# A change to a kernel

A Trainium2 kernel in raw Bass. Each change is traced through the code before it is run; then its result is given, and at the end why.

## The inputs

From the reference program:

~~~python
D_MODEL = 1024
BATCH = 1
SEQ = 256
DEPTH = 1
POOL_GROUPS = 4
POOL_WINDOWS = (2, 4, 8, 16)
POOL_GROUP_W = 128
POOL_W = POOL_GROUPS * POOL_GROUP_W
POOL_OUT_GROUP_W = D_MODEL // POOL_GROUPS
ATTN_HEADS = 16
HEAD_DIM = 64
ATTN_W = ATTN_HEADS * HEAD_DIM
Q_BLOCK = 128
N_BRANCH = 2
IN_W = POOL_W + 3 * ATTN_W + ATTN_HEADS + N_BRANCH * D_MODEL
PEER_HEADS = 8
N_KEYS = 128
N_EXPERTS = N_KEYS * N_KEYS
PEER_HALF = 128
PEER_KEY_DIM = 2 * PEER_HALF
PEER_TOPK = 16
TOK_CHUNK = 128
N_MOD = 6
EPS = 1e-6
NEG_INF = -1e30
DEPTH_2 = 2
N_A_LAYERS = DEPTH_2 // 2
N_B_LAYERS = DEPTH_2 - N_A_LAYERS
D_FF = 2816
RWKV_HEAD = 64
RWKV_HEADS = D_MODEL // RWKV_HEAD
LORA_DECAY = 64
LORA_AAA = 64
LORA_GATE = 160
RWKV_LN_EPS = 64e-5
N_SHIFT_MIX = 6
DIFF_HEAD = 64
DIFF_HEADS = D_MODEL // (2 * DIFF_HEAD)
DIFF_V_HEAD = 2 * DIFF_HEAD
NORM_EPS = 1e-6
SUBLN_EPS = 1e-5
_drawn_inputs = setup_inputs
def setup_inputs(seed=0):
    out = dict(first_inputs(seed))
    for name, value in second_inputs(seed + 1).items():
        if name != "x":
            out[name + "_2"] = value
    return out
def setup_inputs(seed=0):
    import zlib
    import numpy as np
    out = dict(_drawn_inputs(seed))
    spreads = {}
    factors = {'norm1_g': 3.675,
     'pool_scale': 4.824,
     'norm2_g': 8.656,
     'ffn_norm_2': 3.25,
     'mix_norm_2': 4.357,
     'rwkv_w1_2': 7.176,
     'rwkv_w2_2': 6.918,
     'rwkv_a0_2': 4.648,
     'rwkv_k_k_2': 64.0,
     'rwkv_k_a_2': 8.0,
     'rwkv_ln_g_2': 64.0,
     'rwkv_ln_b_2': 64.0,
     'kv_norm_2': 44.414,
     'k_norm_2': 52.389,
     'diff_q_norm_2': 64.0,
     'diff_subln_2': 64.0,
     'diff_lambda_2': 3.587}
    for name, (base, spread) in spreads.items():
        noise = np.random.default_rng([zlib.crc32(name.encode()), seed]).standard_normal(out[name].shape)
        drawn = base * np.exp(spread * noise) if base else spread * noise
        out[name] = __import__('jax').numpy.asarray(drawn.astype(out[name].dtype))
    for name, factor in factors.items():
        out[name] = (out[name] * factor).astype(out[name].dtype)
    return out
~~~

## The kernel

This version passes the check below. Parts that the changes do not touch are left out, as marked.

~~~python
import math
from contextlib import ExitStack
import concourse.bass as bass
from concourse import mybir
F32 = mybir.dt.float32
F32R = mybir.dt.float32r
U32 = mybir.dt.uint32
I32 = mybir.dt.int32
ALU = mybir.AluOpType
ACT = mybir.ActivationFunctionType
AXX = mybir.AxisListType.X
P = 128
D = 1024
T = 256
KT = D // P
TT = T // P
WRING = 3
SLOTW = 2048
CW = SLOTW // KT
EPS = 1e-6
NEG = -1e30
HEADS, DH = 16, 64
PEER_HEADS, TOPK, NKEYS = 8, 16, 128
# ... lines 24 to 34 left out
BASE, NSLOTS = {}, 0
# ... lines 36 to 49 left out
        self.engine, self.done, self.count = engine, done, 0
# ... lines 51 to 53 left out
    def wait(self):
        if self.count:
            self.engine.wait_ge(self.done, self.count)
def build_program(nc, A, out):
    ctx = ExitStack()
    with ctx:
# ... lines 60 to 62 left out
        def S(name):
            if name not in sems:
                sems[name] = ctx.enter_context(nc.semaphore(name))
            return sems[name]
        w_raw = [sb(f"w_raw{i}", [P, SLOTW]) for i in range(WRING)]
        w_hi = [sb(f"w_hi{i}", [P, SLOTW], F32R) for i in range(WRING)]
        w_lo = [sb(f"w_lo{i}", [P, SLOTW], F32R) for i in range(WRING)]
        x = sb("x", [P, TT, D])
        hf = sb("hf", [P, KT, T])
# ... lines 72 to 75 left out
        big = sb("big", [P, 8 * SLOTW])
        aux = sb("aux", [P, 6400])
        ident = sb("ident", [P, P])
        ones = sb("ones", [P, T])
        amask = sb("amask", [P, 384])
        wkv_masks = sb("wkv_masks", [P, 5, P])
# ... lines 82 to 86 left out
        small = sb("small", [P, 256])
        stat = sb("stat", [P, 24])
        w_f = sb("w_f", [P, KT, HEADS])
        bank = [ctx.enter_context(nc.psum_tensor(f"bank{i}", [P, 512], F32)) for i in range(8)]
        def bigs(i, count=1):
            return big[:, i * SLOTW:(i + count) * SLOTW]
# ... lines 93 to 107 left out
        low16, low_far, up16, up_strict, up_incl = (wkv_masks[:, i, 0:DH] for i in range(5))
        ident64 = wkv_masks[:, 0, DH:P]
# ... lines 110 to 221 left out
            def o(n, i, r):
                load_slot(sp, n, r, w_out[:, bass.ds(i * 2, 2), :])
# ... lines 224 to 267 left out
        def fresh_products(pe, b, wh, wl, hi, lo, mode, ready, late_low=None):
# ... lines 269 to 291 left out
        def project(pe, n, hi, lo, mode, ready=None):
# ... lines 293 to 449 left out
        def load_root(act):
            act.activation(root_probe, eps_column, ACT.Sqrt)
# ... lines 452 to 801 left out
        dve_order = []
# ... lines 803 to 924 left out
        def block1_pe(pe):
# ... lines 926 to 980 left out
            def values(p):
                pe.wait_ge(S("att_pT"), 2 * p + 2)
                if p >= 2:
                    pe.wait_ge(S("att_out"), p - 1)
                for qt, j, kt in ((0, 0, 0), (1, 1, 0), (1, 2, 1)):
                    for e in range(2):
                        h, ch = 2 * p + e, slice(DH * e, DH * (e + 1))
                        mm = pe.matmul(bank[6 + p % 2][ch, qt * P:(qt + 1) * P], vtok[:, kt, h * DH:(h + 1) * DH],
                                       att_pT[:, h % 4, j * P:(j + 1) * P], start=(kt == 0), stop=(kt == qt))
                mm.then_inc(S("att_pv"), 1)
# ... lines 991 to 1032 left out
        def block1_act(act, hi):
# ... lines 1034 to 1044 left out
            def exps(h):
# ... lines 1046 to 1048 left out
                for qt in range(TT):
                    keys = slice(P * qt, P * qt + P * (qt + 1))
# ... lines 1051 to 1171 left out
        def pool_windows(dve, o):
# ... lines 1173 to 1177 left out
            for level in range(4):
                shift, dst = 1 << level, win[:, level % 2, :, :]
# ... lines 1180 to 1266 left out
        def peer_pe(pe):
# ... lines 1268 to 1293 left out
            def query_piece(n, piece):
# ... lines 1295 to 1300 left out
                part, pair = divmod(piece, KT // 2)
# ... lines 1302 to 1307 left out
            for i in range(STEPS):
                unit, at = divmod(i, TOPK)
# ... lines 1310 to 1331 left out
        def peer_act(act, hi):
# ... lines 1333 to 1364 left out
            for i in range(STEPS):
                unit, at = divmod(i, TOPK)
# ... lines 1367 to 1477 left out
        def peer_dve(dve, lo, o):
# ... lines 1479 to 1520 left out
            def fold_masks():
                dve.wait_ge(S("masks"), 1)
                o(dve.tensor_copy(wkv_masks[DH:P, :, 0:DH], wkv_masks[DH:P, :, DH:P]))
# ... lines 1524 to 1529 stand in the diff
                dve.wait_ge(S("peer_x"), tt + 1)
                o(dve.tensor_tensor(v_out[:, tt, :], x[:, tt, :], final_gain, ALU.mult))
# ... lines 1532 to 1544 left out
            for i in range(STEPS):
                unit, at = divmod(i, TOPK)
# ... lines 1547 to 1572 left out
        RKV = BASE["rkv"]
# ... lines 1574 to 1577 left out
        rT, kkT, keyT, vT, sig, aT = fm(bigs(3)), fm(bigs(1)), fm(bigs(4)), fm(bigs(5)), fm(bigs(6)), fm(bigs(7))
        scratch, kk_squares, growth = fm(bigs(2)), fm(aux[:, 0:SLOTW]), fm(aux[:, 2 * SLOTW:3 * SLOTW])
# ... lines 1580 to 1582 left out
        lw2, la2 = aux[0:LORA, 2304:3328], aux[LORA:2 * LORA, 2304:3328]
        lg2 = [aux[:, 3328:4352], aux[:, 4352:5376]]
        mid_w, mid_a = amask[0:LORA, 0:T], amask[LORA:2 * LORA, 0:T]
        mid_g = [big[:, 5 * SLOTW:5 * SLOTW + T], big[:, 5 * SLOTW + T:5 * SLOTW + 2 * T]]
# ... lines 1587 to 1649 stand in the diff
                      head_rows[:, :]):
                o(pool.memset(m, 1.0))
# ... lines 1652 to 1672 left out
            pool.affine_select(out=half_ones[:, :], in_=half_ones[:, :], compare_op=ALU.is_ge, fill=0.0, base=DH - 1,
                               pattern=[[DH, 2]], channel_multiplier=-1).then_inc(S("masks"), 1)
# ... lines 1675 to 1720 left out
        def rwkv_pe(pe):
            pe.wait_ge(S("square_sum"), 2)
            for k in (0, 1, 4, 5, 6, 7):
                if k >= 4 and k % 2 == 0:
                    pe.wait_ge(S("mix_squares"), 4 * ROOTS.index(3) + k // 2 + 1)
# ... lines 1726 to 1761 left out
            for j in range(4):
                project(pe, RKV + 8 + j, hh, hl, "F", fresh(pe, "mix_hi", 5, 2, "mix_v") if j == 0 else None)
                if j == 0:
                    pe.wait_ge(S("masks"), 1)
# ... lines 1766 to 1768 left out
                    head_spread_pe(pe, 0)
            def turn_values(c, ks):
# ... lines 1771 to 1778 stand in the diff
            for c in (2, 3):
                turn_values(c, range(KT - 2))
            pe.wait_ge(S(f"proj_free{fourth}"), (projection_number(RKV + 12) + 1 - fourth) // 2)
# ... lines 1782 to 1787 left out
            for kp in range(4):
                for k in (2 * kp, 2 * kp + 1):
                    for g in range(2):
                        ch = slice(g * DH, (g + 1) * DH)
                        mm = pe.matmul(bank[4 + kp][ch, (k % 2) * T:(k % 2 + 1) * T], ones[ch, 0:DH], scratch[ch, k, :],
                                       start=True, stop=True)
                mm.then_inc(S("bonus_sum"), 1)
# ... lines 1795 to 1801 stand in the diff
                for k in range(KT):
                    for g in range(2):
                        ch, to, col0 = HALF[1 - g], HALF[g], (k % 2) * T + c * CHUNK
# ... lines 1805 to 1807 left out
                    if c == CHUNKS - 1 and k % 2:
                        mm.then_inc(S("mix_turned"), 1)
            keep_warm(pe, 7)
# ... lines 1811 to 1987 stand in the diff
            dve.wait_ge(S("y_square"), c + 1)
            return dve.tensor_reduce(y_columns(y_stat, c), y_chunk(bigs(2), c), AXX, ALU.add)
# ... lines 1990 to 2026 stand in the diff
            for kp in range(4):
# ... lines 2028 to 2031 left out
            def mix_hi(i, position):
                act.wait_ge(S("mixed"), position - 1)
                act.wait_ge(S("slot_done"), RKV + 4 * i)
                act.activation(hh[:, :, :], mixed[(position - 1) % 2], ACT.Copy).then_inc(S("mix_hi"), 1)
# ... lines 2036 to 2049 left out
            for j in range(4):
                hi.upto(RKV + j + 2)
                b, free = evac_ready(act, RKV + j)
                act.activation(rT[:, 2 * j:2 * j + 2, :], b[:, :], ACT.Copy).then_inc(free, 1)
# ... lines 2054 to 2056 left out
            act.activation(mid_a, bank[3][LORA:2 * LORA, 0:T], ACT.Copy).then_inc(S("lora_act"), 1)
# ... lines 2058 to 2076 left out
            for j in range(4):
                hi.upto(RKV + 4 + j + 2)
                if j == 3:
                    act.wait_ge(S("mixed"), 5)
                    act.wait_ge(S("slot_done"), RKV + 8)
# ... lines 2082 to 2102 left out
            act.activation(growth, hf[:, :, :], ACT.Exp, scale=DECAY).then_inc(S("decays"), 1)
            act.wait_ge(S("decays"), 1)
            act.activation(carry, carry, ACT.Exp, scale=-DECAY)
            act.activation(hf[:, :, :], hf[:, :, :], ACT.Exp, scale=-DECAY).then_inc(S("decays"), 1)
            act.activation(sig, sig, ACT.Exp, scale=-DECAY).then_inc(S("decays"), 1)
            def values_out(j):
                b, free = evac_ready(act, RKV + 8 + j)
                act.activation(vT[:, 2 * j:2 * j + 2, :], b[:, :], ACT.Copy).then_inc(free, 1)
# ... lines 2111 to 2117 left out
            act.wait_ge(S("w_lo"), RKV + 13)
            for i, c in enumerate((2, 3, 0, 1)):
# ... lines 2120 to 2125 stand in the diff
            for kp in range(4):
                act.wait_ge(S("mix_turned"), kp + 1)
# ... lines 2128 to 2131 left out
            for kp in range(4):
                act.wait_ge(S("mix_scaled"), kp + 1)
                act.activation(hh[:, 2 * kp:2 * kp + 2, :], scratch[:, 2 * kp:2 * kp + 2, :], ACT.Copy)\
# ... lines 2135 to 2140 stand in the diff
                for k in (2 * kp, 2 * kp + 1):
                    v = dve.scalar_tensor_tensor(out=hf[:, k, :], in0=xf[:, k, :], scalar=col("mix0", k), in1=rms_row,
# ... lines 2143 to 2155 left out
            def mix(position, m):
                to = mixed_g if position == 4 else mixed[(position - 1) % 2]
# ... lines 2158 to 2217 left out
            lo.upto(RKV + 11)
            head_scale_dve(dve, 0, kkT, 1.0)
            lo.upto(RKV + 12)
            dve.wait_ge(S("head_normed"), 4)
            o(dve.tensor_tensor(aT, aT, kkT, ALU.mult))
            dve.wait_ge(S("decays"), 1)
            dve.tensor_tensor(keyT, keyT, growth, ALU.mult).then_inc(S("wkv_in"), 1)
            o.wait()
            dve.tensor_tensor(aT, aT, growth, ALU.mult).then_inc(S("wkv_in"), 1)
            dve.wait_ge(S("decays"), 2)
            dve.wait_ge(S("bonus_rk"), 1)
            dve.tensor_tensor(rT, rT, hf[:, :, :], ALU.mult).then_inc(S("wkv_in"), 1)
            dve.wait_ge(S("decays"), 3)
            dve.scalar_tensor_tensor(out=kkT, in0=kkT, scalar=-1.0, in1=sig, op0=ALU.mult, op1=ALU.mult)\
               .then_inc(S("wkv_in"), 1)
            lo.upto(RKV + 13)
            dve.wait_ge(S("v_turned"), CHUNKS)
            for kp in range(4):
                dve.wait_ge(S("bonus_sum"), kp + 1)
                part = vT[:, 2 * kp:2 * kp + 2, :]
                dve.tensor_tensor(part, part, bank[4 + kp][:, :], ALU.mult).then_inc(S("bonus_v"), 1)
# ... lines 2239 to 2245 stand in the diff
            dve.wait_ge(S("y_root"), 1)
            o(dve.reciprocal(y_stat, y_stat))
# ... lines 2248 to 2262 left out
        KV, DQ = BASE["kv"], BASE["diff_q"]
# ... lines 2264 to 2272 left out
        def head_squares_act(act, values, squares, j):
            act.wait_ge(S("head_scaled"), (0 if values is k_sh else 4) + j + 1)
# ... lines 2275 to 2363 left out
        def diff_pe(pe):
# ... lines 2365 to 2384 left out
            def scores(h):
                for c in range(2):
                    if h >= 1:
                        pe.wait_ge(S("df_masked"), 2 * h - 1 + c)
                    ch = slice(DH * c, DH * (c + 1))
# ... lines 2390 to 2401 left out
            def values(h):
                pe.wait_ge(S("att_pT"), 16 + h + 1)
                if h >= 2:
                    pe.wait_ge(S("att_out"), 8 + h - 1)
                for qt, j, kt in ((0, 0, 0), (1, 1, 0), (1, 2, 1)):
                    mm = pe.matmul(bank[6 + h % 2][:, qt * P:(qt + 1) * P], df_pT[:, h % 2, j * P:(j + 1) * P],
                                   v_sh[:, kt, h * P:(h + 1) * P], start=(kt == 0), stop=(kt == qt))
                mm.then_inc(S("att_pv"), 1)
# ... lines 2410 to 2481 left out
        def diff_dve(dve, lo, o):
# ... lines 2483 to 2486 left out
            dve.tensor_reduce(lam_exp, lam_products, AXX, ALU.add).then_inc(S("lam_dve"), 1)
            gain_lo(dve, 7)
            dve.wait_ge(S("lam_exp"), 1)
            dve.scalar_tensor_tensor(out=lam_row, in0=lam_exp[:, 1:2], scalar=-LAM_INIT, in1=lam_exp[:, 0:1],
                                     op0=ALU.add, op1=ALU.subtract).then_inc(S("lam_dve"), 1)
# ... lines 2492 to 2522 left out
            def combine(h):
# ... lines 2524 to 2531 left out
                for qt in range(TT):
                    s0, s1 = (df_s[:, h % 3, c, key_span(qt)] for c in range(2))
# ... lines 2534 to 2543 left out
            def normalise(half):
                dve.wait_ge(S("o_ms"), half + 1)
                heads = slice(4 * half, 4 * half + 4)
# ... lines 2547 to 2562 left out
        def _(sp):
            for name, count in PHASES:
                if name.startswith("ffn"):
                    ffn_sp(sp, int(name[3]))
                elif name == "w_in":
                    front_sp(sp)
# ... lines 2569 to 2575 stand in the diff
                cols = slice(half * 512, (half + 1) * 512)
                sp.wait_ge(S("out_ready"), part + 1)
                sp.dma_start(out[0].rearrange("(a p) d -> p a d", p=P)[:, tt, cols], out_tok[:, tt, cols])\
                  .then_inc(S("stored"), 16)
            sp.wait_ge(S("stored"), 16 * 4)
# ... lines 2581 to 2654 left out
~~~

## The check

Each version is built for the chip and then run in the instruction-level simulator with its race detector on. The run must end, and the outputs must be finite and agree with the reference within bounds. A version can fail by a data race, a semaphore race, a deadlock, NaN or inf, wrong values, a read of memory that it has not written, or a refusal by the build. The simulator fills memory that was never written with NaN and refuses most reads of bytes that still belong to an earlier tile. The race detector takes semaphore waits and drains, with what follows from them, as order. Queue order serves between TensorE's matmuls and transposes, except in the row-tile case below; on another engine it does not order a compute instruction's write after an earlier compute instruction's read, whatever the distance. It also counts as data races, when nothing orders them, two engines on one PSUM bank and 32-partition quadrant, reads included; two matmuls from different row tiles of one tiling mode into one bank and quadrant; and two Pool instructions in which different Q7 cores both read or both write the same 16 partitions, the cores being counted from each operand's start partition. A wait on an engine's compute instruction covers its earlier compute instructions. Most reads of SBUF or PSUM bytes last written under another tensor's name are refused, padding included.

## Change 1, to the kernel above

~~~diff
--- before.py
+++ after.py
@@ -1524,6 +1524,9 @@
                 o.wait()
                 for half in (slice(0, DH), slice(DH, P)):
                     o(dve.tensor_copy(wkv_masks[half, 0, DH:P], ident[half, half]))
+                for at, first, second in ((1, 2, 3), (2, 4, 4), (3, 4, 4), (4, 3, 2)):
+                    for half, mask in ((slice(0, DH), first), (slice(DH, P), second)):
+                        o(dve.tensor_copy(wkv_masks[half, at, DH:P], wkv_masks[half, mask, 0:DH]))
                 o.wait()
             def final_scale(tt):
                 dve.wait_ge(S("final_gain"), 16)
@@ -1587,63 +1590,60 @@
         CHUNK, CHUNKS = 64, T // 64
         chunk_mid = small[:, 0:KT * CHUNKS]
         carry = small[:, 32:32 + (CHUNKS - 1) * KT]
-        y_stat, y_mean = small[:, 144:176], small[:, 176:208]
+        y_stat = small[:, 144:176]
         one_minus_ka = small[:, 248:256]
         flat = "p k t -> p (k t)"
-        tok_bk = bigs(6).rearrange("p (b w c) -> p b w c", b=2, w=2)
+        centre = aux[:, 12 * 512:12 * 512 + DH]
         v_tok = w_raw[(RKV + 12) % WRING][:, :].rearrange("p (c n) -> p c n", c=CHUNKS)
         y_tok = hf[:, :, :].rearrange(flat)
         def head_groups(tile2048):
             return tile2048.rearrange("p (g c) -> p g c", c=DH)
-        kept = aux[:, 0:12 * 512].rearrange("p (b m n) -> p b m n", b=2, m=6)
-        spare = bigs(2).rearrange("p (m n) -> p m n", m=4)
+        mix_tiles = [[aux[:, (2 * b + h) * 1024:(2 * b + h + 1) * 1024] for h in range(2)] for b in range(2)]
+        tok_bk = aux[:, 8 * 512:10 * 512].rearrange("p (h n) -> p h n", h=2)
+        solved = aux[:, 10 * 512:12 * 512].rearrange("p (m n) -> p m n", m=2)
+        low = big[:, 2 * SLOTW:3 * SLOTW].rearrange("p (m n) -> p m n", m=4)
+        powers = big[:, 6 * SLOTW:7 * SLOTW].rearrange("p (m n) -> p m n", m=4)
         chain_flat = w_raw[(RKV + 13) % WRING][:, :].rearrange("p (m n) -> p m n", m=4)
-        state = chain_flat[:, 3]
+        mixed_x, state = chain_flat[:, 1], chain_flat[:, 3]
+        inputs = big[:, :].rearrange("p (s n) -> p s n", n=SLOTW)
         def group(flat512, g):
             return flat512[:, g * T:(g + 1) * T]
         def wkv_matrices(c, g):
-            t_inv, n_1, n_2, key_mix, key_out, beta_out = (group(kept[:, c % 2, m], g) for m in range(6))
-            return dict(T=t_inv, N1=n_1, N2=n_2, K=key_mix, RK=key_out, RB=beta_out, D=group(spare[:, 0], g),
-                        Dt=group(spare[:, 1], g), D2=group(spare[:, 2], g), D2t=group(spare[:, 3], g),
-                        D4=group(spare[:, 0], g), D4t=group(spare[:, 1], g), D8=group(spare[:, 2], g),
-                        N=group(spare[:, 2], g), E=group(chain_flat[:, 0], g), x=group(chain_flat[:, 1], g),
-                        u=group(chain_flat[:, 2], g), S=group(state, g))
+            return dict(T=group(powers[:, c % 2], g), D2=group(powers[:, 2], g), D2t=group(powers[:, 3], g),
+                        D8=group(powers[:, 2], g), D4t=group(powers[:, 3], g),
+                        D=group(low[:, 0], g), D4=group(low[:, 0], g), E=group(low[:, 1 + c % 2], g), N1=group(low[:, 3], g),
+                        u=group(solved[:, 0], g), W=group(solved[:, 1], g), x=group(mixed_x, g), S=group(state, g))
+        def wkv_mix(c, g, h):
+            return mix_tiles[c % 2][h][:, g * 512:(g + 1) * 512].rearrange("p (j w n) -> p j w n", j=4, w=2)
+        def wkv_tok(g, h):
+            return group(tok_bk[:, h], g)
         HALF = [slice(0, DH), slice(DH, P)]
-        SWAPPED = ("D", "Dt", "D2", "D2t", "D4", "D4t", "D8", "T", "E", "x")
-        WKV_TERMS = {"D": (("be", "al"), ("al", "be")), "K": (("ka", "al"),), "RB": (("be", "rh"),), "RK": (("ka", "rh"),),
-                     "D2": (("Dt", "D"), ("D", "Dt")), "D4": (("D2t", "D2"), ("D2", "D2t")), "D8": (("D4t", "D4"),),
-                     "T1": (("D2", "T"),), "T2": (("D4", "T"),), "T3": (("D8", "T"),), "N": (("T", "E"), ("E", "T")),
-                     "N2": (("N", "N1"),), "be": (("be", "I"),), "ka": (("ka", "I"),), "x": (("K", "v"), ("al", "S")),
-                     "u": (("T", "x"),), "u1": (("N1", "u"),), "u2": (("N2", "u"),),
-                     "S": (("be_tok", "u"), ("ka_tok", "v"), ("I", "S")), "y": (("RK", "v"), ("rh", "S"), ("RB", "u"))}
-        SUMMED = ("x", "S", "y")
-        def wkv_terms(step):
-            name, c = step
-            return [t for t in range(len(WKV_TERMS[name])) if not (name in SUMMED and "S" in WKV_TERMS[name][t] and c == 0)]
+        mix_masks = [wkv_masks[:, 1:3, DH:P], wkv_masks[:, 3:5, DH:P]]
+        low_masks = wkv_masks[:, 0:2, 0:DH]
         def wkv_tick(c, i):
-            return [([("N2", c), ("be", c + 1), ("K", c + 1)], [("D", c + 1)]),
-                    ([("D2", c + 1)], [("x", c)]),
-                    ([("D4", c + 1)], [("u", c)]),
-                    ([("T1", c + 1), ("u1", c), ("D8", c + 1)], []),
-                    ([("T2", c + 1), ("u2", c), ("ka", c + 1)], []),
-                    ([("T3", c + 1), ("S", c)], [("y", c)]),
-                    ([("RB", c + 1), ("RK", c + 1)], [("N", c + 1)])][i]
+            return [[("S", c - 1), ("D", c + 1), ("y", c - 1)],
+                    [("X", c), ("P", c + 1)],
+                    [("u", c), ("N1", c), ("D2", c + 1)],
+                    [("D4", c + 1), ("TD", c + 1), ("w1", c)],
+                    [("w2", c), ("T2", c + 1), ("D8", c + 1), ("B", c)],
+                    [("w3", c), ("T3", c + 1), ("V", c), ("KV", c + 1)]][i]
         def wkv_live(step):
             name, c = step
-            return 0 <= c < CHUNKS - (name in ("be", "ka", "S"))
-        def wkv_rounds(c, i):
-            straight, crossed = ([(step, t) for step in lane if wkv_live(step) for t in wkv_terms(step)]
-                                 for lane in wkv_tick(c, i))
-            return [[lane[r] for lane in (straight, crossed) if r < len(lane)] for r in range(max(len(straight), len(crossed)))]
-        WKV_PE = [(step, g) for c in range(-1, CHUNKS) for i in range(7) for g in range(2)
-                  for beside in wkv_rounds(c, i) for step, t in beside if t == wkv_terms(step)[-1]]
-        ON_ACT = ("N2", "be", "ka", "D2", "D4", "D8", "x", "u", "y", "N")
-        WKV_ACT = [(step, g) for step, g in WKV_PE if step[0] in ON_ACT]
-        WKV_DVE = [(part, g) for step, g in WKV_PE if step[0] not in ON_ACT
-                   for part in ([("D", step[1]), ("E", step[1])] if step[0] == "D" else [step])]
+            return (name == "X") <= c < CHUNKS - (name in ("S", "B", "V"))
+        WKV_STEPS = [(step, g) for c in range(-1, CHUNKS + 1) for i in range(6) for g in range(2)
+                     for step in wkv_tick(c, i) if wkv_live(step)]
+        def wkv_parts(parts):
+            return [((part, step[1]), g) for step, g in WKV_STEPS for part in parts(step)]
+        def wkv_act_parts(step):
+            name, c = step
+            return {"X": ["x", "yp"], "KV": ["x", "yp"] if c == 0 else [], "D2": ["D2"], "D4": ["D4"], "D8": ["D8"],
+                    "N1": ["u", "N1"], "B": ["B"]}.get(name, [])
+        def wkv_dve_parts(step):
+            name, c = step
+            return {"D": ["DE"], "TD": ["T1", "D4t"]}.get(name, [name] if name in ("S", "y", "P", "w1", "w2", "w3", "T2", "T3") else [])
+        WKV_ACT, WKV_DVE = wkv_parts(wkv_act_parts), wkv_parts(wkv_dve_parts)
         def wkv_count(order, name, c, g):
             return order.index(((name, c), g)) + 1
-            return 2 * TICK[step] + g + 1
         def masks_pool(pool):
             o = pool_order[0]
             for m in (*raw_masks, head_pick[:, :, :], half_ones[:, :],
@@ -1771,8 +1771,8 @@
                 for k in ks:
                     for g in range(2):
                         ch = slice(g * DH, (g + 1) * DH)
-                        mm = pe.matmul(bank[c][ch, k * DH:(k + 1) * DH], vT[ch, k, c * CHUNK:(c + 1) * CHUNK],
-                                       ident[ch, ch], start=True, stop=True)
+                        mm = pe.matmul(bank[c][HALF[1 - g], k * DH:(k + 1) * DH], vT[ch, k, c * CHUNK:(c + 1) * CHUNK],
+                                       centre[ch, :], start=True, stop=True)
                 return mm
             third, fourth = (projection_number(RKV + 10 + j) % 2 for j in range(2))
             pe.wait_ge(S(f"proj_free{third}"), (projection_number(RKV + 12) + 1 - third) // 2)
@@ -1795,7 +1795,7 @@
             pe.wait_ge(S("wkv_in"), 4)
             pe.wait_ge(S("v_tok"), CHUNKS)
             wkv_pe(pe)
-            pe.wait_ge(S("wkv_act"), wkv_count(WKV_ACT, "y", CHUNKS - 1, 1))
+            pe.wait_ge(S("wkv_dve"), wkv_count(WKV_DVE, "y", CHUNKS - 1, 1))
             keep_warm(pe, 14)
             for c in range(CHUNKS):
                 pe.wait_ge(S("mix_normed"), c + 1)
@@ -1811,177 +1811,220 @@
             for n in range(BASE["rwkv_o"], BASE["rwkv_o"] + 4):
                 project(pe, n, hh, hl, "F", fresh(pe, "mix_out_hi", 0, 2, "rwkv_y") if n == BASE["rwkv_o"] else None)
         def wkv_pe(pe):
+            def act(name, c, g):
+                pe.wait_ge(S("wkv_act"), wkv_count(WKV_ACT, name, c, g))
+            def dve(name, c, g):
+                pe.wait_ge(S("wkv_dve"), wkv_count(WKV_DVE, name, c, g))
+            def written(name, c, g):
+                pe.wait_ge(S("wkv_mm"), wkv_count(WKV_STEPS, name, c, g))
             def ready(step, g):
                 name, c = step
-                def act(name, c):
-                    pe.wait_ge(S("wkv_act"), wkv_count(WKV_ACT, name, c, g))
-                def dve(name, c):
-                    pe.wait_ge(S("wkv_dve"), wkv_count(WKV_DVE, name, c, g))
-                if name == "D":
-                    if c == 0 and g == 1:
-                        pe.wait_ge(S("bonus_v"), 4)
-                    if c > 0:
-                        dve("E", c - 1)
-                elif name == "K":
-                    if c == 0 and g == 1:
-                        pe.wait_ge(S("bonus_v"), 4)
-                    if c > 0:
-                        dve("RK", c - 1)
-                elif name == "be":
+                ahead = 0 <= c + 1 < CHUNKS
+                if name == "S":
+                    act("B", c, g)
+                    dve("w3", c, g)
+                    written("V", c, g)
+                elif name == "D":
                     if c == 0 and g == 1:
                         pe.wait_ge(S("bonus_v"), 4)
                     if c > 1:
-                        dve("S", c - 2)
-                elif name == "N2":
-                    act("N", c)
+                        written("V", c - 2, g)
+                elif name == "y":
+                    dve("w3", c, g)
+                    if ahead:
+                        dve("T3", c + 1, g)
+                elif name == "X":
+                    dve("S", c - 1, g)
+                    written("KV", c, g)
+                elif name == "P":
+                    dve("DE", c, g)
+                    if c > 1:
+                        dve("y", c - 2, g)
+                elif name == "u":
+                    act("x", c, g)
+                    dve("T3", c, g)
+                    if ahead:
+                        dve("P", c + 1, g)
+                    elif c > 0:
+                        dve("y", c - 1, g)
+                elif name == "N1":
+                    dve("DE", c, g)
+                elif name == "D2":
+                    dve("P", c, g)
+                elif name == "w1":
+                    act("N1", c, g)
+                elif name == "D4":
+                    act("D2", c, g)
+                elif name == "TD":
+                    act("D2", c, g)
+                    pe.wait_ge(S("wkv_t"), 2 * c + g + 1)
                     if c > 0:
-                        dve("S", c - 1)
+                        act("N1", c - 1, g)
+                elif name == "w2":
+                    dve("w1", c, g)
+                    if ahead:
+                        dve("D4t", c + 1, g)
+                elif name == "D8":
+                    act("D4", c, g)
+                    dve("D4t", c, g)
+                elif name == "T2":
+                    act("D4", c, g)
+                    dve("D4t", c, g)
+                elif name == "B":
+                    dve("w1", c, g)
+                elif name == "w3":
+                    dve("w2", c, g)
+                    if ahead:
+                        dve("T2", c + 1, g)
+                elif name == "T3":
+                    act("D8", c, g)
+                    dve("T2", c, g)
+                elif name == "V":
+                    act("B", c, g)
+                    if ahead:
+                        act("D8", c + 1, g)
+                else:
+                    dve("P", c, g)
+                    if c > 0:
+                        act("B", c - 1, g)
+            for step, g in WKV_STEPS:
+                ready(step, g)
+                wkv_products(pe, step, g).then_inc(S("wkv_mm"), 1)
+        WKV_BANK = {"S": (1, 0), "V": (1, 0), "D": (1, 1), "y": (0, 0), "u": (0, 0), "N1": (0, 1), "w1": (3, 0), "D4": (1, 0),
+                    "w2": (0, 0), "T2": (0, 1), "D8": (1, 0), "w3": (0, 0), "T3": (0, 1)}
+        def wkv_slot(name, g):
+            b, side = WKV_BANK[name]
+            return bank[4 * g + b][:, side * T:(side + 1) * T]
+        def wkv_pair(b, g):
+            return bank[4 * g + b][:, :].rearrange("p (j w n) -> p j w n", j=4, w=2)
+        def wkv_sides(b, g):
+            return bank[4 * g + b][:, :].rearrange("p (w j n) -> p w j n", w=2, j=4)
+        def wkv_products(pe, step, g):
+            name, c = step
+            m = wkv_matrices(c, g)
+            alone = dict(start=True, stop=True, skip_group_check=True)
+            def own(h, j):
+                return HALF[h], slice(j * DH, (j + 1) * DH)
+            def beside(h, j, s0, s1):
+                off = (4 * g + j) * T + c * CHUNK
+                step = 1 if s1 > s0 else -1
+                return inputs[HALF[h], s0:s1 + step:s1 - s0, off:off + CHUNK]
+            def keys(h, j):
+                return beside(h, j, 7, 4) if h == 0 else beside(h, j, 4, 7)
+            def queries(h, j):
+                return beside(h, j, 1, 3) if h == 0 else beside(h, j, 3, 1)
+            def values(h, j):
+                return v_tok[HALF[1 - h], c, (4 * g + j) * DH:(4 * g + j + 1) * DH]
+            if name == "P":
+                for j in range(4):
+                    for h in range(2):
+                        mm = pe.matmul(wkv_pair(h, g)[:, j], keys(h, j), queries(h, j), **alone)
+            elif name == "B":
+                for j in range(4):
+                    for h in range(2):
+                        mm = pe.matmul(bank[4 * g + 2 + h][:, j * DH:(j + 1) * DH], keys(h, j), ident64[HALF[h], :], **alone)
+            elif name == "D":
+                for j in range(4):
+                    for h in range(2):
+                        r, col = own(h, j)
+                        off = (4 * g + j) * T + c * CHUNK
+                        mm = pe.matmul(wkv_slot("D", g)[r, col], inputs[r, 1, off:off + CHUNK], inputs[r, 7, off:off + CHUNK], **alone)
+            elif name == "D2":
+                for w, (lhs, rhs) in enumerate((("Dt", "D"), ("D", "Dt"))):
+                    for j in range(4):
+                        for h in range(2):
+                            r, col = own(h, j)
+                            pick = {"Dt": wkv_mix(c, g, h)[r, j, h], "D": m["D"][r, col]}
+                            mm = pe.matmul(wkv_sides(1, g)[r, w, j], pick[lhs], pick[rhs], **alone)
+            elif name == "TD":
+                for j in range(4):
+                    for h in range(2):
+                        r, col = own(h, j)
+                        both = powers[r, c % 2:4:3 - c % 2, g * T + j * DH:g * T + (j + 1) * DH]
+                        mm = pe.matmul(wkv_sides(0, g)[r, :, j], m["D2"][r, col], both, **alone)
+            elif name == "KV":
+                for j in range(4):
+                    for h in range(2):
+                        mm = pe.matmul(bank[4 * g + 2 + h][:, j * DH:(j + 1) * DH],
+                                       wkv_mix(c, g, h)[HALF[1 - h], j].rearrange("p w n -> p (w n)"), values(h, j),
+                                       start=(j == 0), stop=(c == 0 and j == 3), skip_group_check=True)
+            elif name == "X":
+                for j in range(4):
+                    for h in range(2):
+                        r, col = own(h, j)
+                        mm = pe.matmul(bank[4 * g + 2 + h][:, col], queries(h, j), m["S"][r, col],
+                                       start=False, stop=(j == 3), skip_group_check=True)
+            elif name == "V":
+                for j in range(4):
+                    for h in range(2):
+                        r, col = own(h, j)
+                        mm = pe.matmul(wkv_slot("V", g)[r, col], wkv_tok(g, h)[HALF[1 - h], col], values(h, j),
+                                       start=(j == 0), stop=False, skip_group_check=True)
+            elif name == "S":
+                if c > 0:
+                    for h in range(2):
+                        pe.matmul(wkv_slot("S", g)[HALF[h], :], ident[HALF[h], HALF[h]], m["S"][HALF[h], :],
+                                  start=False, stop=False, skip_group_check=True)
+                for j in range(4):
+                    for h in range(2):
+                        r, col = own(h, j)
+                        mm = pe.matmul(wkv_slot("S", g)[r, col], wkv_tok(g, h)[r, col], m["W"][r, col],
+                                       start=False, stop=(j == 3), skip_group_check=True)
+            elif name == "y":
+                for j in range(4):
+                    for h in range(2):
+                        r, col = own(h, j)
+                        mm = pe.matmul(wkv_slot("y", g)[HALF[1 - h], col], wkv_mix(c, g, h)[r, j, 1 - h], m["W"][r, col], **alone)
+            else:
+                lhs, rhs = {"D4": ("D2t", "D2"), "D8": ("D4t", "D4"), "T2": ("D4", "T"), "T3": ("D8", "T"), "N1": ("E", "T"),
+                            "u": ("T", "x"), "w1": ("N1", "u"), "w2": ("N1", "W"), "w3": ("N1", "W")}[name]
+                for j in range(4):
+                    for h in range(2):
+                        r, col = own(h, j)
+                        mm = pe.matmul(wkv_slot(name, g)[r, col], m[lhs][r, col], m[rhs][r, col], **alone)
+            return mm
+        def wkv_written(engine, name, c, g):
+            last = {"S": ("D", c + 2), "DE": ("D", c), "u": ("N1", c), "w2": ("T2", c + 1), "w3": ("T3", c + 1), "T1": ("TD", c),
+                    "D4t": ("TD", c), "x": ("X", c), "yp": ("X", c)}.get(name, (name, c))
+            if not wkv_live(last):
+                last = ("KV", 0) if name in ("x", "yp") else (name, c)
+            engine.wait_ge(S("wkv_mm"), wkv_count(WKV_STEPS, *last, g))
+        def wkv_act(act):
+            for (name, c), g in WKV_ACT:
+                m = wkv_matrices(c, g)
+                wkv_written(act, name, c, g)
+                if name == "x":
+                    for h in range(2):
+                        a = act.activation(m["x"][HALF[h], :], bank[4 * g + 2 + h][HALF[h], 0:T], ACT.Copy)
+                elif name == "yp":
+                    for h in range(2):
+                        r = HALF[1 - h]
+                        a = act.activation(y_tok[r, c * 512 + g * T:c * 512 + (g + 1) * T], bank[4 * g + 2 + h][r, 0:T], ACT.Copy)
                 elif name == "D2":
-                    dve("D", c)
-                    act(*(("be", c) if c < CHUNKS - 1 else ("N2", c - 1)))
-                elif name == "x":
-                    dve("K", c)
-                    act("N", c)
-                    if c > 0:
-                        dve("S", c - 1)
-                elif name == "D4":
-                    act("D2", c)
-                    pe.wait_ge(S("wkv_t"), 2 * c + g + 1)
-                elif name == "u":
-                    act("x", c)
-                    dve("T3", c)
-                elif name == "T1":
-                    act("D2", c)
-                    dve("K", c)
-                elif name == "u1":
-                    act("u", c)
-                    dve(*(("K", c + 1) if c < CHUNKS - 1 else ("RK", c)))
-                elif name == "D8":
-                    act("D4", c)
-                elif name == "T2":
-                    act("D4", c)
-                    dve("T1", c)
-                    if c > 0:
-                        dve("u1", c - 1)
-                elif name == "u2":
-                    act("N2", c)
-                    dve("u1", c)
-                elif name == "ka":
-                    act("D8", c)
-                elif name == "T3":
-                    act("D8", c)
-                    dve("T2", c)
-                    if c > 0:
-                        dve("u2", c - 1)
-                elif name == "S":
-                    act("ka", c)
-                    act(*(("ka", c + 1) if c + 1 < CHUNKS - 1 else ("D8", c + 1)))
-                    dve("u2", c)
-                elif name == "y":
-                    dve("RK", c)
-                    dve("u2", c)
-                elif name == "RB":
-                    dve("T3", c)
-                elif name == "RK":
-                    dve("T3", c)
-                else:
-                    dve("T3", c)
-                    dve("E", c)
-                    if c > 0:
-                        act("y", c - 1)
-            for c in range(-1, CHUNKS):
-                for i in range(7):
-                    for g in range(2):
-                        for beside in wkv_rounds(c, i):
-                            for step, t in beside:
-                                if t == 0:
-                                    ready(step, g)
-                            for j in range(4):
-                                for step, t in beside:
-                                    for half in range(2):
-                                        mm = wkv_product(pe, step, t, g, j, half)
-                                    if j == 3 and t == wkv_terms(step)[-1]:
-                                        mm.then_inc(S("wkv_mm"), 1)
-        BESIDE = {"T1": ("u1", -1), "T2": ("u2", -1), "N2": ("be", 1), "RB": ("RK", 0)}
-        def wkv_written(step, g):
-            other, shift = BESIDE.get(step[0], (step[0], 0))
-            last = (other, step[1] + shift)
-            return wkv_count(WKV_PE, *(last if wkv_live(last) else step), g)
-        WKV_BANK = {"D": 2, "K": 0, "RB": 0, "RK": 0, "T1": 0, "T2": 0, "T3": 0, "u1": 0, "u2": 0, "S": 1,
-                    "N2": 1, "be": 1, "ka": 1, "D2": 1, "D4": 1, "D8": 1, "x": 3, "u": 3, "y": 3, "N": 3}
-        SECOND = ("RK", "u1", "u2", "be", "ka", "u")
-        def wkv_slot(name, g, t=0):
-            side = 1 if name in SECOND or (t == 1 and name not in SUMMED) else 0
-            return bank[4 * g + WKV_BANK[name]][:, side * T:(side + 1) * T]
-        def wkv_product(pe, step, t, g, j, half):
-            name, c = step
-            lhs, rhs = WKV_TERMS[name][t]
-            tok = slice(c * CHUNK, (c + 1) * CHUNK)
-            m = wkv_matrices(c, g)
-            crossing = WKV_BANK[name] >= 2
-            rows = HALF[1 - half if lhs in SWAPPED else half]
-            out_rows = HALF[half if (lhs in SWAPPED) == crossing else 1 - half]
-            def tile(name):
-                if name in ("al", "be", "ka", "rh"):
-                    return {"al": kkT, "be": aT, "ka": keyT, "rh": rT}[name][rows, 4 * g + j, tok]
-                if name == "v":
-                    return v_tok[rows, c, (4 * g + j) * DH:(4 * g + j + 1) * DH]
-                if name in ("be_tok", "ka_tok"):
-                    w = ("be_tok", "ka_tok").index(name)
-                    return tok_bk[rows, c % 2, w, (4 * g + j) * DH:(4 * g + j + 1) * DH]
-                if name == "I":
-                    return ident[rows, rows]
-                return m[name][rows, j * DH:(j + 1) * DH]
-            terms = wkv_terms(step) if name in SUMMED else [t]
-            return pe.matmul(wkv_slot(name, g, t)[out_rows, j * DH:(j + 1) * DH], tile(lhs), tile(rhs),
-                             start=(t == terms[0] and (len(terms) == 1 or j == 0)),
-                             stop=(t == terms[-1] and (len(terms) == 1 or j == 3)), skip_group_check=True)
-        def wkv_act(act):
-            for step, g in WKV_ACT:
-                name, c = step
-                if step == ("y", CHUNKS - 1) and g == 0:
-                    for earlier in range(CHUNKS - 1):
-                        y_square_act(act, earlier)
-                    load_root(act)
-                m = wkv_matrices(c, g)
-                act.wait_ge(S("wkv_mm"), wkv_written(step, g))
-                both = bank[4 * g + WKV_BANK[name]][:, :].rearrange("p (w n) -> p w n", w=2)
-                if name in ("be", "ka"):
-                    a = act.activation(tok_bk[:, c % 2, ("be", "ka").index(name), g * T:(g + 1) * T], wkv_slot(name, g), ACT.Copy)
-                elif name in ("D2", "D4"):
-                    pair = slice(2, 4) if name == "D2" else slice(0, 2)
-                    a = act.activation(spare[:, pair, g * T:(g + 1) * T], both, ACT.Copy)
-                elif name == "N":
-                    act.activation(m["N"], wkv_slot("N", g, 0), ACT.Copy)
-                    a = act.activation(m["N1"], wkv_slot("N", g, 1), ACT.Copy)
-                elif name == "y":
-                    a = act.activation(y_tok[:, c * 512 + g * T:c * 512 + (g + 1) * T], wkv_slot("y", g), ACT.Copy)
+                    a = act.activation(powers[:, 2:4, g * T:(g + 1) * T],
+                                       bank[4 * g + 1][:, :].rearrange("p (w n) -> p w n", w=2), ACT.Copy)
+                elif name == "B":
+                    for h in range(2):
+                        a = act.activation(wkv_tok(g, h), bank[4 * g + 2 + h][:, 0:T], ACT.Copy)
                 else:
                     a = act.activation(m[name], wkv_slot(name, g), ACT.Copy)
                 a.then_inc(S("wkv_act"), 1)
         def wkv_pool(pool):
             for c in range(CHUNKS):
                 for g in range(2):
-                    m = wkv_matrices(c, g)
-                    pool.wait_ge(S("wkv_dt"), 2 * c + g + 1)
-                    pool.tensor_tensor(m["T"].rearrange("p (j n) -> p j n", j=4), m["Dt"].rearrange("p (j n) -> p j n", j=4),
-                                       ident64.unsqueeze(1).to_broadcast([P, 4, DH]), ALU.add).then_inc(S("wkv_t"), 1)
+                    pool.wait_ge(S("wkv_dve"), wkv_count(WKV_DVE, "P", c, g))
+                    for h in range(2):
+                        r = HALF[h]
+                        p = pool.tensor_tensor(wkv_matrices(c, g)["T"][r, :].rearrange("p (j n) -> p j n", j=4),
+                                               wkv_mix(c, g, h)[r, :, h], ident64[r, :].unsqueeze(1).to_broadcast([DH, 4, DH]),
+                                               ALU.add)
+                    p.then_inc(S("wkv_t"), 1)
         def y_chunk(flat2048, c):
             return flat2048[:, c * 512:(c + 1) * 512].rearrange("p (g d) -> p g d", d=DH)
         def y_columns(stat32, c):
             return stat32[:, c * KT:(c + 1) * KT]
-        def y_centre(dve, c):
-            o = dve_order[0]
-            dve.wait_ge(S("wkv_act"), wkv_count(WKV_ACT, "y", c, 1))
-            o(dve.tensor_reduce(y_columns(y_stat, c), y_chunk(y_tok, c), AXX, ALU.add))
-            o.wait()
-            o(dve.tensor_scalar(y_columns(y_mean, c), y_columns(y_stat, c), 1.0 / DH, None, ALU.mult))
-            o.wait()
-            dve.tensor_tensor(y_chunk(y_tok, c), y_chunk(y_tok, c),
-                              y_columns(y_mean, c).unsqueeze(2).to_broadcast([P, KT, DH]), ALU.subtract)\
-               .then_inc(S("y_centred"), 1)
         def y_square_act(act, c):
-            act.wait_ge(S("y_centred"), c + 1)
+            act.wait_ge(S("wkv_dve"), wkv_count(WKV_DVE, "y", c, 1))
             act.activation(bigs(2)[:, c * 512:(c + 1) * 512], y_tok[:, c * 512:(c + 1) * 512], ACT.Square)\
                .then_inc(S("y_square"), 1)
         def y_square_sum(dve, c):
@@ -1990,37 +2033,31 @@
         def wkv_dve(dve):
             def heads(m):
                 return m.rearrange("p (j n) -> p j n", j=4)
-            def each(mask):
-                return mask.unsqueeze(1).to_broadcast([P, 4, DH])
-            for step, g in WKV_DVE:
-                name, c = step
-                if g == 0 and step == ("T1", 2):
-                    y_centre(dve, 0)
-                if g == 0 and step == ("T1", 3):
-                    y_centre(dve, 1)
-                if g == 0 and step == ("u1", CHUNKS - 1):
-                    y_centre(dve, 2)
+            for (name, c), g in WKV_DVE:
                 m = wkv_matrices(c, g)
-                if name == "D":
-                    dve.wait_ge(S("wkv_mm"), wkv_count(WKV_PE, "D", c, g))
-                    dve.tensor_tensor(heads(m["Dt"]), heads(wkv_slot("D", g, 0)), each(up16), ALU.mult).then_inc(S("wkv_dt"), 1)
-                    v = dve.tensor_tensor(heads(m["D"]), heads(wkv_slot("D", g, 1)), each(low16), ALU.mult)
-                elif name == "E":
-                    if c == 0:
-                        dve.wait_ge(S("w_lo"), RKV + 14)
-                    v = dve.tensor_tensor(heads(m["E"]), heads(wkv_slot("D", g, 1)), each(low_far), ALU.mult)
+                wkv_written(dve, name, c, g)
+                if name == "S":
+                    after = carry[:, c * KT + 4 * g:c * KT + 4 * g + 4].unsqueeze(2).to_broadcast([P, 4, DH])
+                    v = dve.tensor_tensor(heads(m["S"]), heads(wkv_slot("S", g)), after, ALU.mult)
+                elif name == "DE":
+                    product = heads(wkv_slot("D", g)).unsqueeze(1).to_broadcast([P, 2, 4, DH])
+                    masks = low_masks.unsqueeze(2).to_broadcast([P, 2, 4, DH])
+                    v = dve.tensor_tensor(low[:, 0:2 + c % 2:1 + c % 2, g * T:(g + 1) * T].rearrange("p w (j n) -> p w j n", j=4),
+                                          product, masks, ALU.mult)
+                elif name == "P":
+                    for h in range(2):
+                        v = dve.tensor_tensor(wkv_mix(c, g, h), wkv_pair(h, g),
+                                              mix_masks[h].unsqueeze(1).to_broadcast([P, 4, 2, DH]), ALU.mult)
+                elif name == "y":
+                    y = y_tok[:, c * 512 + g * T:c * 512 + (g + 1) * T]
+                    v = dve.tensor_tensor(y, y, wkv_slot("y", g), ALU.add)
+                elif name in ("T1", "T2", "T3"):
+                    product = bank[4 * g][:, 0:T] if name == "T1" else wkv_slot(name, g)
+                    v = dve.tensor_tensor(m["T"], m["T"], product, ALU.add)
+                elif name == "D4t":
+                    v = dve.tensor_copy(m["D4t"], bank[4 * g][:, T:2 * T])
                 else:
-                    dve.wait_ge(S("wkv_mm"), wkv_written(step, g))
-                    product = wkv_slot(name, g)
-                    if name in ("K", "RB", "RK"):
-                        mask = up_strict if name == "K" else up_incl
-                        v = dve.tensor_tensor(heads(m[name]), heads(product), each(mask), ALU.mult)
-                    elif name == "S":
-                        after = carry[:, c * KT + 4 * g:c * KT + 4 * g + 4].unsqueeze(2).to_broadcast([P, 4, DH])
-                        v = dve.tensor_tensor(heads(m["S"]), heads(product), after, ALU.mult)
-                    else:
-                        sum_ = m["T" if name[0] == "T" else "u"]
-                        v = dve.tensor_tensor(sum_, sum_, product, ALU.add)
+                    v = dve.tensor_tensor(m["W"], m["u"], wkv_slot(name, g), ALU.add)
                 v.then_inc(S("wkv_dve"), 1)
         def rwkv_act(act, hi):
             load_root(act)
@@ -2120,6 +2157,9 @@
                 act.wait_ge(S("v_turned"), i + 1)
                 act.activation(v_tok[:, c, :], bank[c][:, :], ACT.Copy).then_inc(S("v_tok"), 1)
             wkv_act(act)
+            for c in range(CHUNKS - 1):
+                y_square_act(act, c)
+            load_root(act)
             y_square_act(act, CHUNKS - 1)
             act.wait_ge(S("y_ms"), 1)
             act.activation(y_stat, y_stat, ACT.Sqrt).then_inc(S("y_root"), 1)
@@ -2135,6 +2175,7 @@
                    .then_inc(S("mix_out_hi"), 1)
             hi.upto(BASE["rwkv_o"] + 5)
         def rwkv_dve(dve, lo, o):
+            dve.tensor_scalar(centre, ident64, 1.0 / DH, None, ALU.subtract)
             dve.tensor_scalar(one_minus_mu, vec[:, COL["mu0"]:COL["mu0"] + KT], -1.0, 1.0, ALU.mult, ALU.add)
             rms_inverse(dve, 3)
             def scaled(kp):
@@ -2239,7 +2280,6 @@
             wkv_dve(dve)
             for c in range(CHUNKS - 1):
                 o(y_square_sum(dve, c))
-            y_centre(dve, CHUNKS - 1)
             o(y_square_sum(dve, CHUNKS - 1))
             o.wait()
             dve.tensor_scalar(y_stat, y_stat, 1.0 / DH, RWKV_EPS, ALU.mult, ALU.add).then_inc(S("y_ms"), 1)
@@ -2569,7 +2609,7 @@
                 else:
                     for n in range(BASE[name], BASE[name] + count):
                         if n == RKV + 15:
-                            sp.wait_ge(S("wkv_mm"), len(WKV_PE))
+                            sp.wait_ge(S("wkv_mm"), len(WKV_STEPS))
                         load_slot(sp, n, n % WRING, slot_source(n))
             for part in range(4):
                 half, tt = divmod(part, TT)
~~~

### Trace

1. Hunks in order.
   - `fold_masks`: eight DVE copies into `wkv_masks[half, at, DH:P]`, at = 1..4.
   - Definitions: `centre` = aux 6144..6207, `mix_tiles` aux 0..4095, `tok_bk` 4096..5119, `solved` 5120..6143; `low` in big slot 2, `powers` in slot 6; x and S in `chain_flat`; new six-tick schedule.
   - `turn_values`: rhs `centre`, output half swapped.
   - PE end wait moves to `wkv_dve`.
   - `wkv_pe`, `wkv_products`, `wkv_act`, `wkv_pool`, `wkv_dve` rewritten; `y_centre` and `wkv_dt` removed.
   - ACT squares and `load_root` move after `wkv_act`.
   - `rwkv_dve` writes `centre`; the sp wait counts `WKV_STEPS`.

2. Masks. Copies read columns 0:DH and write DH:P, after the first fold's `o.wait()`, and end in another. Slot 1 holds up16 / up_strict, slot 2 incl / incl, slot 3 incl / incl, slot 4 up_strict / up16. For h=0, `keys` is `7:3:-3`, slots 7,4 (aT, keyT); `queries` is `1:4:2` (kkT, rT). Rows 0-63 are aT, so (aT,kk) gets up16, (aT,r) incl, (key,kk) strict, (key,r) incl. For h=1, keys 4,7 and queries `3:0:-2` = 3,1 give the mirrored order, and slots 3,4 match it. Negative steps stay in range (7,4 and 3,1).

3. Centring. `centre` = I - 1/64, symmetric, so v is centred over its head channels. y is linear in v and in S, which is built from centred v, so `y_centre` is replaced. The bonus still uses `vT`. Rows at `HALF[1 - g]` fit `values(h)`, reading `HALF[1 - h]`. `centre` lies past growth's end 6144 and inside 6400. PE's later waits on DVE work cover its write. Earlier-phase users of aux 6144+ are in left-out lines.

4. Algebra. D = L near, Dt its transpose. `D2` = Dt^T D = L²; `TD` gives (L^T)²T and D4t; T2 and T3 add L^4 and L^8. `both` for c=0 is `0:4:3` = 0,3; for c=1 `1:4:2` = 1,3. N1 = E^T T, and w1, w2, w3 give three far corrections, enough for four 16-row blocks. X adds queries·S to KV; y adds RB·W; S is tok·W + key·v + S, times carry.

5. PSUM accumulation. Do starts wipe a live group? KV starts at j=0 in bank 4g+2+h; X continues with no other writer of those banks between tick 5 and tick 1. V starts bank 4g+1 at j=0 for each half; S follows in tick 0 before `D`, whose start comes after S is complete. Data survives a bit clear, so DVE still reads S correctly.

6. Row tiles in one bank. KV h=0 uses rows 64-127, X rows 0-63, same bank: `written("KV", c, g)` stands before X. V uses `HALF[1 - h]`, S uses `r`: `written("V", c, g)` does it; D has `written("V", c - 2, g)`. D8 before V: `act("D8", c + 1, g)`. y writes `HALF[1 - h]` after T3: `dve("T3", c + 1, g)`. B after X: PE already waited `act("N1", c, g)` at w1, and the ACT order puts yp before it. KV(c) after B: `act("B", c - 1, g)`.

7. PE against readers by bank. Bank 4g: u is read after N1 (`"u": ("N1", c)`); TD(c+1) waits `act("N1", c)`; w2 waits D4t(c+1), read after T2; w3 waits w2 and T2(c+1), read after T3. P(c) waits y(c-2); u waits P(c+1), or y(2) at c=3. Bank 4g+1: S is read after D(c+2); P waits DE, later than S on DVE; D2 waits P; D4, D8 wait ACT. D(1) in tick 0 has no named wait, but T3(0) waited `act("D8", 0)`. Bank 4g+3: w1 after yp, B after `dve("w1")`. ACT and DVE meet in bank 4g only with PE steps between. All ordered.

8. First trip, c=-1: D(0), P(0), D2, D4, TD, T2, D8, T3, KV(0). V(-1), u(-1) are dead. Banks 0-3 are free by `v_tok`, 4-7 by `bonus_v`, waited at g=1. Last, c=4: only y(3). c=3: X, u, N1, w1..w3; B, V dead, S(2) and y(2) live, D(4) dead, so S(2) waits on itself. x at c=0 falls to `("KV", 0)`. Every wait of PE names an earlier step, and a reader that waits for a later step than its own waits within the same tick, so no cycle appears.

9. SBUF reuse. mix(c) is overwritten by P(c+2), after y(c) on PE, and Pool's read is covered by `wkv_t`. D4t overwrites D2t after TD, with D4 earlier. E alternates low[1], low[2]; N1(c) reads it before DE(c+2). u(c) overwrites u(c-1) after PE waited `dve("w3", c-1)`. y_tok gets yp from ACT, then DVE adds: PE's y came after a wait on act N1, later than yp. That closes the missing direct wait.

10. Removed `dve.wait_ge(S("w_lo"), RKV + 14)`. Does x overwrite raw weights early? `lo.upto(RKV + 13)` runs on DVE before `wkv_dve`, and the old DVE wait for RKV+14 could pass only if the increment was independent or already issued there. If it is DVE's own, x(0) and S(0) follow DE and P, which cover it. The body of `lo` is left out.

11. Squares in slot 2. ACT's last part is N1(3); then squares of c=0..2 overwrite low[0..2], whose last reader, N1(3), is done. low[3] = N1(3) is needed by w3(3); square 3 waits for y(3), later. Sum and root keep `y_square`, `y_ms`.

12. Pool. Two 64-partition adds per step, all operands starting at the same half, no PSUM; the same core mapping repeats for each half. `then_inc` on the second covers the first; counts 2c+g+1 agree. The T buffer's reader N1(c-2) precedes P(c).

13. DVE operands: each `tensor_tensor` has at most one PSUM input and starts at partition 0; the shapes of `DE` and `P` are [P,2,4,64] and [P,4,2,64]. TD's output is 128 columns within one bank. Legal.

14. Weighing: no fault is found. The riskiest new access is KV then X in one bank from opposite row tiles, closed by `written("KV", c, g)`. Left-out users of aux 6144+ and the `lo` body remain the doubt. The forecast is a pass.

Verdict before the run: it passes the check (chance of passing: 77 in 100).

### Result

The version was refused by the build.

~~~text
AssertionError: matmul: the stationary operand (lhsT) lowers to [[16384, 64], [-6144, 2], [1, 64]], which must be a [K, M] pattern with exactly one free dimension (got 3 dims including the partition dim); slice or rearrange lhsT so its free dims merge (the compiler back end: "RHS AP can only have one free dimension")
  line 2670, in _: rwkv_pe(pe)
  line 1797, in rwkv_pe: wkv_pe(pe)
  line 1892, in wkv_pe: wkv_products(pe, step, g).then_inc(S("wkv_mm"), 1)
  line 1921, in wkv_products: mm = pe.matmul(wkv_pair(h, g)[:, j], keys(h, j), queries(h, j), **alone)
~~~

## Trying a fix

The build refuses a stationary operand lowered to [[16384, 64], [-6144, 2], [1, 64]]: 64 partitions, then two free dims. The traceback puts it in `P`, at `keys(h, j)`. `beside(0, j, 7, 4)` slices slots 7 and 4, which are 3 * 2048 = 6144 elements apart, so its dims of 2 and 64 cannot merge. The rewritten `wkv_products` brought this in: `P` and `B` pass `keys(h, j)` as `lhsT`, and `X` passes `queries(h, j)`, whose slots 1 and 3 are 4096 apart. All three need the repair. Each product must load one slot at a time, giving M = 64, and put entry w of the pair on output rows `HALF[w]`, where the 128-row form put it. Splitting at the matmuls needs no copied inputs. `queries` may remain the moving operand, and `KV` already merges its contiguous `w n`.

~~~diff
--- before.py
+++ after.py
@@ -1919,9 +1919,12 @@
                 for j in range(4):
                     for h in range(2):
-                        mm = pe.matmul(wkv_pair(h, g)[:, j], keys(h, j), queries(h, j), **alone)
+                        for w in range(2):
+                            mm = pe.matmul(wkv_pair(h, g)[HALF[w], j], keys(h, j)[:, w], queries(h, j), **alone)
             elif name == "B":
                 for j in range(4):
                     for h in range(2):
-                        mm = pe.matmul(bank[4 * g + 2 + h][:, j * DH:(j + 1) * DH], keys(h, j), ident64[HALF[h], :], **alone)
+                        for w in range(2):
+                            mm = pe.matmul(bank[4 * g + 2 + h][HALF[w], j * DH:(j + 1) * DH], keys(h, j)[:, w],
+                                           ident64[HALF[h], :], **alone)
             elif name == "D":
                 for j in range(4):
@@ -1953,6 +1956,7 @@
                     for h in range(2):
                         r, col = own(h, j)
-                        mm = pe.matmul(bank[4 * g + 2 + h][:, col], queries(h, j), m["S"][r, col],
-                                       start=False, stop=(j == 3), skip_group_check=True)
+                        for w in range(2):
+                            mm = pe.matmul(bank[4 * g + 2 + h][HALF[w], col], queries(h, j)[:, w], m["S"][r, col],
+                                           start=False, stop=(j == 3), skip_group_check=True)
             elif name == "V":
                 for j in range(4):
~~~

Every stationary operand now has one free dimension, and the output rows are unchanged. The semaphore still rises once per step, on the last matmul. The products now run as 64x64 tiles, but within one bank a step keeps one row tile, and the waits on `DE`, `P`, `y`, `KV`, `N1` and `w1` separate the neighbours. The two-slot moving operand with a negative step, and faults in the rest of the rewrite that the build had hidden, are the remaining risks. A pass is somewhat more likely than not. Chance of passing: 64 in 100.

The patched version passed the check.

The run confirms that one-slot stationaries are accepted and that two-slot moving operands, negative step included, pass the check; the patched version was not run on a chip. The patch cures the fault for the check and adds no waits. It gives up the single 128-column stationary in `P`, `B` and `X`, whose matmuls go from 8 to 16 per step and group. The refusal named `P` alone, so the `B` and `X` hunks were not tested separately.

## Why change 1 failed

A matmul's stationary operand may have one free dimension beside its partitions; the refusal itself states this rule. Before the change, `tile(lhs)` always gave a single run of 64 columns, such as `[rows, 4 * g + j, tok]` of `kkT` or `aT`, so the rule held by construction. `D` comes before `P` in the new schedule and was built because it still takes such a slice.

On a chip. The build refuses this version, so no program exists and nothing reaches a chip.

The trace in hindsight. Step 2 had the decisive expression in hand. It worked out `7:3:-3`, then closed on "Negative steps stay in range (7,4 and 3,1)". That is true, and the patched version keeps the 3,1 step in the moving operand of `P`, but being in range does not make a slice a legal stationary operand.

Step 13 checked DVE shapes and the `TD` output and ended "Legal". No step wrote out the [step, count] list of a stationary operand.

The printed code carried a hint: `KV` flattens its stationary with `rearrange("p w n -> p (w n)")`, while `keys` is left with two free dimensions. `TD` takes its two-dimensional `both` only as the moving operand, which stands unchanged in the patched version.

Step 14 ranked the row-tile order of `KV` and `X` as the chief risk among new accesses. The wait that closes it, `written("KV", c, g)`, also stands unchanged in the patched version, which passes.

To carry over. When a change feeds a matmul a stationary operand that spans more than one free dimension, such as a strided pair of slices, write out its [step, count] list and check that the free dimensions merge into one; an in-range slice is not enough.
